# A change to a kernel

A Trainium2 kernel in raw Bass. Each change is traced through the code before it is run; then its result is given, and at the end why.

## The inputs

From the reference program:

~~~python
D_MODEL = 1024
BATCH = 1
SEQ = 1024
DEPTH = 1
DEC_BATCH = 1
DEC_SEQ = 256
PAST_LEN = 128
D_MIX = D_MODEL
HEAD_DIM = 64
D_ATTN = D_MIX // 2
N_HEADS = D_ATTN // HEAD_DIM
N_KV_HEADS = 2
Q_PER_KV = N_HEADS // N_KV_HEADS
D_KV = N_KV_HEADS * HEAD_DIM
D_CONV = D_MIX - D_ATTN
CONV_WIDTH = 31
CONV_PAD = CONV_WIDTH // 2
D_IN = D_ATTN + 2 * D_KV + 2 * D_CONV
N_EXPERTS = 16
CAPACITY_FACTOR = 2
D_EXPERT = D_MODEL
GRID_W = 64
ROPE_THETA = 10000.0
ROPE_AXIS_DIM = HEAD_DIM // 2
Q_BLOCK = 128
EPS = 1e-6
kernel_name = "hybrid_conformer_axialgqa_ec_moe_encoder"
_drawn_inputs = setup_inputs
def setup_inputs(seed: int = 0) -> dict:
    key = jax.random.key(seed)
    ks = jax.random.split(key, 24)
    f32 = jnp.float32
    nrm = lambda k, shape, sc: jax.random.normal(k, shape, f32) * sc
    D = D_MODEL
    return {
        "x_prompt": nrm(ks[0], (BATCH, SEQ, D), 1.0),
        "x_sample": nrm(ks[1], (DEC_BATCH, DEC_SEQ, D), 1.0),
        "c_prompt": nrm(ks[2], (BATCH, D), 1.0),
        "c_sample": nrm(ks[3], (DEC_BATCH, D), 1.0),
        "ada_w": nrm(ks[4], (DEPTH, D, 6 * D), 0.5 * D ** -0.5),
        "ada_b": nrm(ks[5], (DEPTH, 6 * D), 0.02),
        "norm_mix": 1.0 + nrm(ks[6], (DEPTH, D), 0.05),
        "w_in": nrm(ks[7], (DEPTH, D, D_IN), D ** -0.5),
        "q_norm": 1.0 + nrm(ks[8], (DEPTH, HEAD_DIM), 0.05),
        "k_norm": 1.0 + nrm(ks[9], (DEPTH, HEAD_DIM), 0.05),
        "conv_w": nrm(ks[10], (DEPTH, CONV_WIDTH, 1, D_CONV), CONV_WIDTH ** -0.5),
        "conv_b": nrm(ks[11], (DEPTH, D_CONV), 0.02),
        "conv_ln_g": 1.0 + nrm(ks[12], (DEPTH, D_CONV), 0.05),
        "conv_ln_b": nrm(ks[13], (DEPTH, D_CONV), 0.02),
        "w_out": nrm(ks[14], (DEPTH, D_MIX, D), D_MIX ** -0.5),
        "norm_ffn": 1.0 + nrm(ks[15], (DEPTH, D), 0.05),
        "w_router": nrm(ks[16], (DEPTH, D, N_EXPERTS), D ** -0.5),
        "w_gate": nrm(ks[17], (DEPTH, N_EXPERTS, D, D_EXPERT), D ** -0.5),
        "w_up": nrm(ks[18], (DEPTH, N_EXPERTS, D, D_EXPERT), D ** -0.5),
        "w_down": nrm(ks[19], (DEPTH, N_EXPERTS, D_EXPERT, D), D_EXPERT ** -0.5),
    }
def setup_inputs(seed=0):
    import zlib
    import numpy as np
    out = dict(_drawn_inputs(seed))
    spreads = {}
    factors = {'ada_b': 3.94,
     'norm_mix': 6.786,
     'q_norm': 8.0,
     'k_norm': 8.0,
     'conv_b': 8.0,
     'conv_ln_g': 7.046,
     'conv_ln_b': 8.0,
     'norm_ffn': 5.212}
    for name, (base, spread) in spreads.items():
        noise = np.random.default_rng([zlib.crc32(name.encode()), seed]).standard_normal(out[name].shape)
        drawn = base * np.exp(spread * noise) if base else spread * noise
        out[name] = __import__('jax').numpy.asarray(drawn.astype(out[name].dtype))
    for name, factor in factors.items():
        out[name] = (out[name] * factor).astype(out[name].dtype)
    return out
~~~

## The kernel

This version passes the check below. Parts that the changes do not touch are left out, as marked.

~~~python
from contextlib import ExitStack
import numpy as np
import concourse.bass as bass
from concourse import mybir
F32 = mybir.dt.float32
F32R = mybir.dt.float32r
U32 = mybir.dt.uint32
ACT = mybir.ActivationFunctionType
ALU = mybir.AluOpType
AX = mybir.AxisListType
P = 128
D = 1024
KC = D // P
SP_TOK, SS_TOK = 1024, 256
TOK = SP_TOK + SS_TOK
NT = TOK // P
NPAIR = NT // 2
HD = 64
NH = 8
NKV = 2
QPK = NH // NKV
DA = NH * HD
DKV = NKV * HD
DC = D - DA
CC = DC // P
TAPS = 31
# ... lines 27 to 30 left out
CAP_P = 2 * SP_TOK // NE
CAP_S = 2 * SS_TOK // NE
CAP = CAP_P + CAP_S
EPS = 1e-6
LOWEST = -1.0
A_PROMPT = PAD
A_SAMPLE = PAD + SP_TOK + 2 * PAD
# ... lines 38 to 46 stand in the diff
ADA_BLOCKS = 6 * D // ADA_BLOCK
ROW_C, ROW_NMIX, ROW_NFFN, ROW_CB, ROW_LG, ROW_LB, ROW_AB = 0, 16, 24, 32, 36, 40, 44
ROWS = ROW_AB + 48
def encoder_layer(nc, x_p, x_s, c_p, c_s, ada_w, ada_b, norm_mix, w_in, q_norm, k_norm, conv_w, conv_b,
                  ln_g, ln_b, w_out, norm_ffn, w_router, w_gate, w_up, w_down, rope_cos, rope_sin,
                  y_p, y_s):
    xn_p = nc.dram_tensor("xn_prompt", (SP_TOK, D), F32).ap()
# ... lines 54 to 56 left out
    Z1 = small + 16384
    Z2 = Z1 + 81920
    Z3 = Z2 + 93184
    at = {"small": small}
    def put(name, shape, dt, offset):
        return nc.alloc_sbuf_tensor_at(name, shape, dt, offset=offset)
# ... lines 63 to 69 left out
    ones = keep("ones", [P, P])
    cols = keep("cols", [P, ROWS])
    taps = keep("taps", [P, CC, TAPS])
# ... lines 73 to 84 left out
    eps_col = keep("eps_col", [P, 1])
# ... lines 86 to 109 left out
    v_one = put("v_one", [P, NT, NKV, HD + 1], F32, Z2 + 61440)
    a_t = put("a_t", [P, CC, A_ROW], F32, Z2 + 71680)
    junk = put("junk", [P, D], F32, Z3 + 4096)
    qk = [put(f"qk{i}", [P, 10, HD], F32, Z3 + 8192 + 2560 * i) for i in range(2)]
    sq = put("sq", [P, 10, HD], F32, Z3 + 13312)
    rot1 = sq
    rot2 = put("rot2", [P, 10, HD], F32, Z3 + 15872)
# ... lines 117 to 123 stand in the diff
    mix_t = put("mix_t", [P, CC, TOK], F32, Z1 + 57344)
# ... lines 125 to 133 stand in the diff
    h2_t = put("h2_t", [P, KC, 2 * P], F32, Z2 + 65536)
    w_hi = put("w_hi", [P, KC, D], F32R, Z2)
# ... lines 136 to 142 stand in the diff
    aff_s = put("aff_s", [NE, SS_TOK], F32, Z2 + 88064)
    top_p = put("top_p", [NE, 2, CAP_P], F32, Z2 + 89088)
    top_s = put("top_s", [NE, 2, CAP_S], F32, Z2 + 90112)
    idx_p = put("idx_p", [NE, CAP_P], U32, Z2 + 90624)
    idx_s = put("idx_s", [NE, CAP_S], U32, Z2 + 91136)
# ... lines 148 to 160 left out
    with ExitStack() as ctx:
        two = [ctx.enter_context(nc.psum_tensor(f"banks{2 * i}", [P, 2, 512], F32)) for i in range(4)]
        def bank(k):
            return two[k // 2][:, k % 2, :]
        def sem(name):
            return ctx.enter_context(nc.semaphore(name))
# ... lines 167 to 175 left out
        fills_made = sem("fills_made")
# ... lines 177 to 187 left out
        x_squared = sem("x_squared")
# ... lines 189 to 192 left out
        t_free = [sem(f"t_free{i}") for i in range(2)]
# ... lines 194 to 203 left out
        rot1_ready = sem("rot1_ready")
        rot2_ready = sem("rot2_ready")
        rotated = sem("rotated")
        high_ready = sem("high_ready")
# ... lines 208 to 214 stand in the diff
        probs_ready = sem("probs_ready")
        turned = sem("turned")
        turn_bank_free = sem("turn_bank_free")
# ... lines 218 to 222 left out
        mean_ready = sem("mean_ready")
        centred = sem("centred")
        squared = sem("squared")
        var_ready = sem("var_ready")
        root_ready = sem("root_ready")
        inv_ready = sem("inv_ready")
        scaled = sem("scaled")
        conv_out = sem("conv_out")
# ... lines 231 to 282 left out
        n_turns = [0]
# ... lines 284 to 295 left out
        def group(p):
            return 1 if p == NPAIR - 1 else 0
# ... lines 298 to 309 left out
        STEPS = sum(ph[2] for ph in phases)
# ... lines 311 to 317 left out
        def last_tile(i, l, first):
            j, t0, _, s0 = phases[i]
            if first:
# ... lines 321 to 334 stand in the diff
            for r, src, n in ((ROW_C, c_p[0], KC), (ROW_C + KC, c_s[0], KC), (ROW_NMIX, norm_mix[0], KC),
                              (ROW_NFFN, norm_ffn[0], KC), (ROW_CB, conv_b[0], CC), (ROW_LG, ln_g[0], CC),
                              (ROW_LB, ln_b[0], CC), (ROW_AB, ada_b[0], 6 * KC)):
# ... lines 338 to 360 left out
            sp.wait_ge(qkv_ready, 2 * NT - 4)
            for b in range(ADA_FIRST, ADA_BLOCKS):
                i = b - ADA_FIRST
                if i == 1:
                    sp.wait_ge(qkv_ready, 2 * NT)
                if i >= 4:
# ... lines 367 to 372 stand in the diff
            down_view = w_down[0].rearrange("e (k q) (s n) -> e s q k n", q=P, n=MC)
            for p in range(NPAIR):
                if p == 0:
                    sp.wait_ge(conv_out, 3 * CC)
                    sp.wait_ge(out_copied, STEPS + 1)
# ... lines 378 to 391 left out
            sp.wait_ge(mix_ready, NT)
# ... lines 393 to 408 left out
        def _(pool):
            pool.memset(ident[:, :], 0.0).then_inc(ident_made, 1)
            pool.memset(ones[:, :], 1.0).then_inc(fills_made, 1)
            pool.memset(eps_col[:, :], EPS).then_inc(fills_made, 1)
# ... lines 413 to 415 left out
            pool.memset(a_t[:, :, 0:A_PROMPT], 0.0).then_inc(fills_made, 1)
            pool.memset(a_t[:, :, A_PROMPT + SP_TOK:A_SAMPLE], 0.0).then_inc(fills_made, 1)
            pool.memset(a_t[:, :, A_SAMPLE + SS_TOK:A_ROW], 0.0).then_inc(fills_made, 1)
            pool.memset(v_one[:, :, :, HD:HD + 1], 1.0).then_inc(fills_made, 1)
            for q in range(NT):
# ... lines 421 to 424 left out
                pool.tensor_tensor(sq[:, :, :], qk[a][:, :, :], qk[a][:, :, :], ALU.mult).then_inc(sq_ready, 1)
# ... lines 426 to 434 left out
            for n in (n_turns[0] - 2, n_turns[0] - 1):
                pool.wait_ge(t_free[n % 2], n // 2 + 1)
# ... lines 437 to 444 left out
            j0, t0, _, _ = phases[0]
# ... lines 446 to 484 left out
            def expert(e, more):
# ... lines 486 to 495 left out
                pool.indirect_dma_start(y_s[0], bass.IndirectOffsetOnAxis(i_now[0:CAP_S, 3:4], axis=0), ye_s[:, :], None,
                                        compute_op=ALU.add).then_inc(scattered, 16)
# ... lines 498 to 503 left out
        def _(act):
            act.wait_ge(cols_ready, 1)
            act.activation(silu_c[:, :], cols[:, ROW_C:ROW_C + 2 * KC], ACT.Silu).then_inc(silu_ready, 1)
# ... lines 507 to 513 left out
            def square_x(p):
# ... lines 515 to 517 left out
                for a in range(2):
                    if p or a:
                        act.wait_ge(x_squared, 2 * p + a)
                    act.activation(junk[:, :], x_in[:, a, :], ACT.Square, accum_out=ss_x[:, a:a + 1]).then_inc(x_squared, 1)
                act.wait_ge(x_squared, 2 * p + 2)
                act.activation(rt_x[:, :], ss_x[:, :], ACT.Sqrt, scale=1.0 / D, bias=eps_col[:, :]).then_inc(x_root, 1)
            def x_out(p, i):
                n = turn_at["x", p] + i
                act.wait_ge(t_ready[n % 2], n // 2 + 1)
                for c in range(2):
                    k = 2 * i + c
                    last = act.activation(h_t[:, (p + 1) % 2, k, :], bank(n % 2)[:, 256 * c:256 * (c + 1)], ACT.Identity,
                                          scale=a1[:, k, group(p):group(p) + 1],
                                          bias=mod[:, SHIFT1 + k, group(p):group(p) + 1])
                last.then_inc(t_free[n % 2], 1)
# ... lines 533 to 544 left out
            def copies(p, a):
# ... lines 546 to 556 left out
                act.activation(rt_q[:, a, :], ss_q[:, a, :], ACT.Sqrt, scale=1.0 / HD, bias=eps_col[:, :]).then_inc(q_root, 1)
# ... lines 558 to 563 left out
            act.wait_ge(fills_made, 6)
# ... lines 565 to 587 left out
                copies(p, 0)
                copies(p, 1)
            copy_rows(ADA_FIRST)
# ... lines 591 to 598 stand in the diff
            act.sem_inc(turn_bank_free, 2)
            def exponent(n, h, nk):
                act.wait_ge(max_ready, n + 1)
                act.activation(probs[:, h % 2, 0:P * nk], two[h % 2][:, :, :].rearrange("p b n -> p (b n)")[:, 0:P * nk], ACT.Exp,
                               bias=negmax[:, h:h + 1]).then_inc(probs_ready, 1)
            def probs_out(n, h, nk):
                act.wait_ge(weighed, n + 1)
                for half in range(2):
                    act.wait_ge(turned, 2 * n + half + 1)
                    kk = nk // 2
                    act.activation(probs_t[:, kk * half:kk * half + kk, h, :],
                                   bank(4 + half)[:, 0:kk * P].rearrange("p (k q) -> p k q", k=kk), ACT.Copy).then_inc(turn_bank_free, 1)
            def mix_out(step, t, j):
                act.wait_ge(out_turned, step + 1)
# ... lines 613 to 631 stand in the diff
                act.activation(w_hi[:, k, :], w_out_sb[:, k, :], ACT.Copy).then_inc(w_hi_ready, 1)
            exponent(0, 0, phases[0][2])
            for i, (j, t0, nt, s0) in enumerate(phases):
                def soft(l, first, last):
                    n = (l + s0) * QPK
                    nxt_nk = nt if not last else phases[i + 1][2] if i + 1 < len(phases) else None
                    for h in range(QPK):
# ... lines 639 to 645 left out
                if t0 == 0:
                    steps_of(act, nt, soft)
                else:
                    soft(0, True, False)
                    high_weights(4 * j)
                    high_weights(4 * j + 1)
                    soft(1, False, True)
# ... lines 653 to 680 stand in the diff
                if q >= 2:
                    act.wait_ge(xn_stored[a], 16 * (q // 2))
                    act.wait_ge(t2_ready[1], 2 * ((q - 2) // 2) + 2)
                if q:
                    act.wait_ge(x1_recip, q)
                act.activation(xn2[:, a, :], x1[:, a, :], ACT.Square, accum_out=ss_x[:, 0:1]).then_inc(x1_squared, 1)
                act.wait_ge(x1_squared, q + 1)
                act.activation(rt_x[:, 0:1], ss_x[:, 0:1], ACT.Sqrt, scale=1.0 / D, bias=eps_col[:, :]).then_inc(x1_root, 1)
            def h2_out(p):
                if p:
                    act.wait_ge(logits_ready, p)
                for i in range(0, 4, 2):
                    n = 4 * p + i
                    act.wait_ge(t2_ready[n % 2], n // 2 + 1)
                    for c in range(2):
                        k = 2 * i + c
                        last = act.activation(h2_t[:, k, :], bank(4 + n % 2)[:, 256 * c:256 * (c + 1)], ACT.Identity,
                                              scale=a2[:, k, group(p):group(p) + 1],
                                              bias=mod[:, SHIFT2 + k, group(p):group(p) + 1])
# ... lines 700 to 712 left out
            def exp_logits(g, t0, t1):
                act.wait_ge(router_shifted, g + 1)
                act.activation(aff[:, t0:t1, :], aff[:, t0:t1, :], ACT.Exp).then_inc(router_exp, 1)
# ... lines 716 to 721 left out
            def y_out(e, half):
                act.wait_ge(y_turned, 2 * e + half + 1)
                act.sem_inc(act_steps, 1)
                act.activation(ye_p[:, 512 * half:512 * half + 512], bank(6), ACT.Copy,
                               scale=g_top_p[:, bass.ds(e, 1)]).then_inc(ye_ready, 1)
                act.activation(ye_s[:, 512 * half:512 * half + 512], bank(7)[0:CAP_S, :], ACT.Copy,
                               scale=g_top_s[0:CAP_S, bass.ds(e, 1)]).then_inc(ye_ready, 1)
            act.wait_ge(top_ready, 4)
            act.sem_inc(ye_ready, 1)
            with act.Fori(0, NE) as e:
                for m in range(KC):
                    act.wait_ge(gate_ready, e * KC + m + 1)
                    act.activation(sil[:, m % 2, :], bank(m % 2)[:, 0:CAP], ACT.Silu).then_inc(silu_done, 1)
# ... lines 735 to 738 left out
        def _(pe):
# ... lines 740 to 767 left out
            def turn_x(p, i):
                n = turn_at["x", p] + i
                pe.wait_ge(x_normed, 2 * p + 2)
                if n >= 2:
                    pe.wait_ge(t_free[n % 2], n // 2)
# ... lines 773 to 777 left out
            def turn_q(p, a, i):
                n = turn_at["q", p, a] + i
                pe.wait_ge(rotated, 2 * p + a + 1)
                pe.wait_ge(t_free[n % 2], n // 2)
# ... lines 782 to 784 left out
            def project_u(p, i, part):
                if i == 0 and part == 0:
                    for b in range(2):
                        n = turn_at["x", p] + 2 + b
                        pe.wait_ge(t_free[n % 2], n // 2 + 1)
# ... lines 790 to 810 left out
            pe.wait_ge(rows_copied, ADA_FIRST)
# ... lines 812 to 841 left out
            def mod_block2(b):
                i = b - ADA_FIRST
                prior = 1 + (ADA_FIRST - 1 - i % 4) // 3 if i % 4 < 3 else 0
                mod_block(b, ada2[i % 4], (i % 4, prior + i // 4 + 1))
            pe.wait_ge(u_gated, CC * NPAIR)
            mod_block2(ADA_FIRST)
            for a in range(2):
# ... lines 849 to 857 stand in the diff
                pe.wait_ge(diag_ready, 4 * n + 4)
                if n >= 2:
                    pe.wait_ge(gate_rows_copied, n - 1)
                for i in range(4):
# ... lines 862 to 870 stand in the diff
                    pe.wait_ge(probs_ready, n - 1)
                k0 = P * t0
                for c in range(0, P * nk, 512):
                    w = min(512, P * nk - c)
                    for part, ks in enumerate((k_hi, k_lo)):
# ... lines 876 to 878 left out
            def turn_probs(n, h, nk):
                pe.wait_ge(probs_ready, n + 1)
                kk = nk // 2
                for half in range(2):
                    pe.wait_ge(turn_bank_free, 2 * n + half + 1)
# ... lines 884 to 887 left out
            def weigh(n, step, h, j, t0, nk):
# ... lines 889 to 891 left out
                for k in range(nk):
                    last = pe.matmul(bank(6)[:, (HD + 1) * h:(HD + 1) * (h + 1)], probs_t[:, k, h, :], v_one[:, t0 + k, j, :],
                                     start=(k == 0), stop=(k == nk - 1))
                last.then_inc(weighed, 1)
            def turn_out(step):
                pe.wait_ge(out_divided, step + 2)
                pe.wait_ge(out_copied, step + 1)
                for c in range(2):
# ... lines 900 to 919 stand in the diff
            j0, t00, nt0, _ = phases[0]
            scores(0, 0, j0, t00, nt0, first=True)
            scores(1, 1, j0, t00, nt0, first=True)
            for i, (j, t0, nt, s0) in enumerate(phases):
                def attend(l, first, last):
                    step = l + s0
# ... lines 926 to 928 left out
                    for h in range(QPK):
# ... lines 930 to 934 left out
                        if h:
                            weigh(n + h - 1, step, h - 1, j, t0, nt)
                        elif behind is not None:
                            weigh(n - 1, step, QPK - 1, *behind)
                        if h == 2 and behind is not None:
                            turn_out(l + (s0 - 1))
                if t0 == 0:
# ... lines 942 to 960 stand in the diff
                attn, conv = tile_parts(mix_lo, c_lo, q)
                pe.wait_ge(s_lo_ready, q + 1)
                for k in range(KC):
                    high = s_hi[:, q % 2, k, :]
                    low = attn[:, k, :] if k < CC else conv[:, k - CC, :]
                    for i, (s, w) in enumerate(((high, w_hi), (high, w_lo), (low, w_hi))):
# ... lines 967 to 990 left out
            pe.wait_ge(root_ready, 3)
            pe.wait_ge(out_copied, STEPS + 1)
# ... lines 993 to 1027 left out
            pe.wait_ge(mix_gated, NT)
# ... lines 1029 to 1087 left out
        def _(dve):
            dve.wait_ge(cols_turned, 1)
            dve.tensor_copy(cols[:, :], bank(0)[:, 0:ROWS]).then_inc(cols_ready, 1)
            dve.tensor_copy(taps[:, :, :], bank(0)[:, 128:128 + CC * TAPS].rearrange("p (c t) -> p c t", c=CC)).then_inc(cols_ready, 1)
            dve.wait_ge(gains_loaded, 64)
            dve.tensor_scalar(gains[:, 0, :], gains[:, 0, :], HD ** -0.5, None, ALU.mult).then_inc(gains_scaled, 1)
            dve.wait_ge(gains_scaled, 1)
            dve.tensor_scalar(ngains[:, :, :], gains[:, :, :], -1.0, None, ALU.mult).then_inc(gains_scaled, 1)
            dve.wait_ge(gains_scaled, 2)
            for g in range(2):
# ... lines 1098 to 1103 left out
                for b in range(2):
                    dve.tensor_tensor(out_c[:, :, :, b], cos_sb[:, :, :], over_tiles(gain[:, :, b]), ALU.mult).then_inc(tables_ready, 1)
                dve.tensor_tensor(out_s[:, :, :, 0], sin_sb[:, :, :], over_tiles(ngain[:, :, 1]), ALU.mult).then_inc(tables_ready, 1)
                dve.tensor_tensor(out_s[:, :, :, 1], sin_sb[:, :, :], over_tiles(gain[:, :, 0]), ALU.mult).then_inc(tables_ready, 1)
            def norm_x(p):
                dve.wait_ge(x_root, p + 1)
                dve.reciprocal(rs_x[:, :], rt_x[:, :]).then_inc(x_recip, 1)
                dve.wait_ge(x_recip, p + 1)
                for a in range(2):
                    dve.tensor_scalar(x_in[:, a, :], x_in[:, a, :], rs_x[:, a:a + 1], None, ALU.mult).then_inc(x_normed, 1)
            norm_x(0)
            dve.wait_ge(rows_turned, ADA_FIRST)
            dve.wait_ge(cols_ready, 2)
            def mod_cols(c0, c1):
                bias = cols[:, ROW_AB + c0:ROW_AB + c1].unsqueeze(2).to_broadcast([P, c1 - c0, 2])
                dve.tensor_tensor(mod[:, c0:c1, :], bank(7)[:, 2 * c0:2 * c1].rearrange("p (c g) -> p c g", g=2), bias,
                                  ALU.add).then_inc(mod_ready, 1)
            mod_cols(0, GATE1)
            dve.wait_ge(mod_ready, 1)
            def scale_of(out, norm_row, scale_col):
                gain = cols[:, norm_row:norm_row + KC].unsqueeze(2).to_broadcast([P, KC, 2])
                dve.scalar_tensor_tensor(out=out[:, :, :], in0=mod[:, scale_col:scale_col + KC, :], scalar=1.0, in1=gain,
                                         op0=ALU.add, op1=ALU.mult).then_inc(scale_ready, 1)
            scale_of(a1, ROW_NMIX, SCALE1)
            dve.wait_ge(scale_ready, 1)
            def x_out(p, i):
# ... lines 1130 to 1136 left out
                last.then_inc(t_free[n % 2], 1)
            def low_out(p, a, i):
# ... lines 1139 to 1150 left out
                last.then_inc(t_free[n % 2], 1)
            def qk_norm(q):
                a = q % 2
                dve.wait_ge(sq_ready, q + 1)
                dve.tensor_reduce(ss_q[:, a, :], sq[:, :, :], AX.X, ALU.add).then_inc(sq_summed, 1)
                dve.wait_ge(q_root, q + 1)
                dve.reciprocal(rs_q[:, a, :], rt_q[:, a, :]).then_inc(q_recip, 1)
                dve.wait_ge(q_recip, q + 1)
                dve.tensor_tensor(qk[a][:, :, :], qk[a][:, :, :], rs_q[:, a, :].unsqueeze(2).to_broadcast([P, 10, HD]),
                                  ALU.mult).then_inc(q_normed, 1)
                dve.wait_ge(q_normed, q + 1)
                for g, h0, nh in ((0, 0, NH), (1, NH, NKV)):
                    tab = rope_c[:, q % 8, g:g + 1, :].to_broadcast([P, nh, HD])
                    dve.tensor_tensor(rot1[:, h0:h0 + nh, :], qk[a][:, h0:h0 + nh, :], tab, ALU.mult).then_inc(rot1_ready, 1)
                dve.wait_ge(rot1_ready, 2 * q + 2)
                dve.wait_ge(rot2_ready, q + 1)
                dve.tensor_tensor(qk[a][:, :, :], rot1[:, :, :], rot2[:, :, :], ALU.add).then_inc(rotated, 1)
            def gate_u(p, i):
                n = CC * p + i
# ... lines 1170 to 1216 stand in the diff
            scale_of(a2, ROW_NFFN, SCALE2)
            for n in range(4):
                if n >= 2:
                    dve.wait_ge(gate_rows_ready, n - 1)
                for i in range(4):
                    k = GATE1 + 4 * (n % 2) + i
                    dve.tensor_scalar(diag[:, n % 2, i, :], ident[:, :], mod[:, k, n // 2:n // 2 + 1], None, ALU.mult).then_inc(diag_ready, 1)
# ... lines 1224 to 1226 left out
                                  ALU.max, negate=True).then_inc(max_ready, 1)
            def divide(step):
                dve.wait_ge(weighed, step * QPK + 2 * QPK)
                o = bank(6)[:, 0:QPK * (HD + 1)].rearrange("q (h d) -> q h d", h=QPK)
# ... lines 1231 to 1288 stand in the diff
                if q >= 2:
                    dve.wait_ge(y_stored[a], 16 * (q // 2))
                    dve.wait_ge(xn2_ready, q - 1)
                g = group(q // 2)
                dve.tensor_tensor(x1[:, a, :], two[a][:, :, :].rearrange("p b n -> p (b n)"), gate1_row[:, g, :], ALU.mult).then_inc(mix_gated, 1)
            def norm_x1(q):
                a = q % 2
                dve.wait_ge(x1_root, q + 1)
                dve.reciprocal(rs_x[:, 0:1], rt_x[:, 0:1]).then_inc(x1_recip, 1)
                dve.wait_ge(x1_recip, q + 1)
                dve.tensor_scalar(xn2[:, a, :], x1[:, a, :], rs_x[:, 0:1], None, ALU.mult).then_inc(xn2_ready, 1)
# ... lines 1300 to 1311 left out
            def tile_low(q):
                dve.wait_ge(s_hi_ready, q + 1)
                attn, conv = tile_parts(mix_t, c_t, q)
                attn_lo, conv_lo = tile_parts(mix_lo, c_lo, q)
                dve.tensor_tensor(attn_lo, attn, s_hi[:, q % 2, 0:CC, :].bitcast(F32), ALU.subtract)
# ... lines 1317 to 1322 stand in the diff
            tile_low(2)
            norm_x1(0)
            gate_mix(1)
# ... lines 1326 to 1336 left out
            def shift_logits(g, t0, t1):
                dve.wait_ge(logits_turned, g + 1)
                lg = bank(7)[:, NE * t0:NE * t1].rearrange("p (t e) -> p t e", e=NE)
                dve.tensor_reduce(smx[:, 0, t0:t1], lg, AX.X, ALU.max).then_inc(router_max, 1)
# ... lines 1341 to 1343 left out
            def affinities(g, t0, t1):
                dve.wait_ge(router_exp, g + 1)
                dve.tensor_reduce(smx[:, 1, t0:t1], aff[:, t0:t1, :], AX.X, ALU.add).then_inc(router_sum, 1)
                dve.wait_ge(router_sum, g + 1)
                dve.reciprocal(smx[:, 2, t0:t1], smx[:, 1, t0:t1]).then_inc(router_inv, 1)
                dve.wait_ge(router_inv, g + 1)
                dve.tensor_tensor(aff[:, t0:t1, :], aff[:, t0:t1, :], smx[:, 2, t0:t1].unsqueeze(2).to_broadcast([P, t1 - t0, NE]),
                                  ALU.mult).then_inc(aff_ready, 1)
# ... lines 1352 to 1366 left out
            for r in range(CAP_P // 8):
# ... lines 1368 to 1382 left out
                if r == 13:
                    dve.wait_ge(aff_turned, 2)
                    dve.tensor_copy(aff_s[:, :], bank(7)[0:NE, 256:256 + SS_TOK]).then_inc(aff_copied, 1)
# ... lines 1386 to 1400 left out
            def token_out(e, k):
# ... lines 1402 to 1404 left out
                dve.tensor_scalar(xe_t[:, k, CAP_P:CAP], b[:, CAP_P:CAP], a2[:, k, 1:2], mod[:, SHIFT2 + k, 1:2],
                                  ALU.mult, ALU.add).then_inc(x_scaled, 1)
            def expert(e, more):
                for m in range(KC):
                    dve.wait_ge(silu_done, KC * e + m + 1)
                    dve.wait_ge(up_ready, KC * e + m + 1)
                    dve.tensor_tensor(hid[:, m, :], sil[:, m % 2, :], bank(2 + m % 2)[:, 0:CAP], ALU.mult).then_inc(hid_ready, 1)
# ... lines 1412 to 1449 left out
~~~

## The check

Each version is built for the chip and then run in the instruction-level simulator with its race detector on. The run must end, and the outputs must be finite and agree with the reference within bounds. A version can fail by a data race, a semaphore race, a deadlock, NaN or inf, wrong values, a read of memory that it has not written, or a refusal by the build. The simulator fills memory that was never written with NaN and refuses most reads of bytes that still belong to an earlier tile.

## Change 1, to the kernel above

~~~diff
--- before.py
+++ after.py
@@ -38,9 +38,10 @@
 A_LEN = A_SAMPLE + SS_TOK + PAD
 A_ROW = A_LEN + 4
 C_SAMPLE = SP_TOK + 2 * PAD
-C_LEN = C_SAMPLE + SS_TOK
-TAPS_FIRST = 7
-TAPS_STEP = (TAPS - TAPS_FIRST) // (SP_TOK // P)
+SPANS = ((0, SP_TOK // 2), (SP_TOK // 2, SP_TOK // 2), (C_SAMPLE, SS_TOK))
+SPAN = SP_TOK // 2
+STEP_TAPS = (2, 3)
+BEFORE = tuple(TAPS - n * (SP_TOK // P) for n in STEP_TAPS)
 SHIFT1, SCALE1, GATE1, SHIFT2, SCALE2, GATE2 = (i * KC for i in range(6))
 ADA_BLOCK = 512
 ADA_FIRST = 2 * D // ADA_BLOCK
@@ -117,7 +118,7 @@
     sig = put("sig", [P, 2, 2 * P], F32, Z3 + 18432)
     ada2 = [put(f"ada2_{i}", [P, KC, ADA_BLOCK], F32, o) for i, o in enumerate((Z1, Z1 + 32768, Z1 + 49152, Z1 + 65536))]
     diag = put("diag", [P, 2, 4, P], F32, Z1 + 32768)
-    c_t = put("c_t", [P, CC, C_LEN], F32, Z3)
+    c_t = [put(f"c_t{i}", [P, CC, n], F32, Z3 + 8192 * i) for i, (_, n) in enumerate(SPANS)]
     w_out_sb = put("w_out_sb", [P, KC, D], F32, Z1)
     probs = put("probs", [P, 2, SP_TOK], F32, Z1 + 32768)
     probs_t = put("probs_t", [P, KC, QPK, P], F32, Z1 + 40960)
@@ -125,9 +126,9 @@
     q_now = put("q_now", [P, 2, P], F32R, Z1 + 77824)
     out_rows = put("out_rows", [P, QPK, HD], F32, Z1 + 78848)
     rsum = put("rsum", [P, QPK, 1], F32, Z1 + 79872)
-    sq_c = [put(f"sq_c{i}", [P, CC, 512], F32, o) for i, o in enumerate((Z1 + 45056, Z1 + 32768))]
-    rt_c = put("rt_c", [P, 512], F32, Z1 + 53248)
-    rs_c = put("rs_c", [P, 512], F32, Z1 + 55296)
+    sq_c = [put(f"sq_c{i}", [P, CC, SPANS[i][1]], F32, o) for i, o in enumerate((Z1 + 16384, Z1 + 45056, Z2 + 88064))]
+    rt_c = [put(f"rt_c{i}", [P, SPANS[i][1]], F32, o) for i, o in enumerate((Z1 + 24576, Z1 + 53248, Z2 + 92160))]
+    rs_c = [put(f"rs_c{i}", [P, SPAN], F32, o) for i, o in enumerate((Z1 + 26624, Z1 + 55296))]
     x_again = put("x_again", [P, 2, D], F32, Z1 + 32768)
     x1 = put("x1", [P, 2, D], F32, Z1 + 40960)
     xn2 = put("xn2", [P, 2, D], F32, Z1 + 49152)
@@ -136,7 +137,7 @@
     w_lo = put("w_lo", [P, KC, D], F32R, Z1)
     s_hi = put("s_hi", [P, 2, KC, P], F32R, Z2 + 73728)
     mix_lo = put("mix_lo", [P, CC, TOK], F32R, Z1 + 57344)
-    c_lo = put("c_lo", [P, CC, C_LEN], F32R, Z3)
+    c_lo = [put(f"c_lo{i}", [P, CC, n], F32R, Z3 + 8192 * i) for i, (_, n) in enumerate(SPANS)]
     logits_t = put("logits_t", [NE, TOK], F32, Z2 + 81920)
     aff = put("aff", [P, NT, NE], F32, Z2 + 87040)
     aff_p = put("aff_p", [NE, SP_TOK], F32, Z1 + 77824)
@@ -208,7 +209,7 @@
         diag_ready = sem("diag_ready")
         gate_rows_ready = sem("gate_rows_ready")
         gate_rows_copied = sem("gate_rows_copied")
-        conv_done = [sem(f"conv_done{c}") for c in range(CC)]
+        conv_done = [[sem(f"conv_done{s}_{c}") for c in range(CC)] for s in range(len(SPANS))]
         q_copied = sem("q_copied")
         scores_ready = sem("scores_ready")
         max_ready = sem("max_ready")
@@ -321,14 +322,11 @@
                 pj, pt0, pnt, _ = phases[i - 1]
                 return s0 - 1, pt0 + pnt - 1, pj
             return l + (s0 - 1), l + (t0 - 1), j
-        SPANS = ((0, 512), (512, 512), (C_SAMPLE, SS_TOK))
-        MEAN_BANK = (1, 1, 0)
-        VAR_BANK = (3, 1, 2)
+        MEAN_BANK = (0, 1, 3)
+        VAR_BANK = (1, 1, 3)
         def tile_parts(t_mix, t_c, q):
-            o = C_SAMPLE + P * (q % 2) if group(q // 2) else P * q
-            return t_mix[:, :, P * q:P * (q + 1)], t_c[:, :, o:o + P]
-        def conv_slices(c, k):
-            return a_t[:, c, k:k + C_LEN]
+            o = P * (q % (SPAN // P))
+            return t_mix[:, :, P * q:P * (q + 1)], t_c[q // (SPAN // P)][:, :, o:o + P]
         block = ctx.enter_context(nc.Block())
         @block.sync
         def _(sp):
@@ -367,6 +365,7 @@
                     sp.wait_ge(rows_ready, b - 3)
                 sp.dma_start(ada2[i % 4][:, :, :], ada_view[b]).then_inc(ada_loaded[i % 4], 16)
             sp.wait_ge(rows_ready, ADA_FIRST + 5)
+            sp.wait_ge(conv_out, CC)
             sp.dma_start(w_out_sb[:, :, :], w_out[0].rearrange("(k q) n -> q k n", q=P)).then_inc(w_out_loaded, 16)
             gate_view = w_gate[0].rearrange("e (k q) (s n) -> e s q k n", q=P, n=MC)
             up_view = w_up[0].rearrange("e (k q) (s n) -> e s q k n", q=P, n=MC)
@@ -591,8 +590,27 @@
             for a in range(2):
                 for i in range(3):
                     high_out(NPAIR - 1, a, i)
+            def squares(s):
+                for c in range(CC):
+                    act.wait_ge(centred, CC * s + c + 1)
+                    act.activation(sq_c[s][:, c, :], c_t[s][:, c, :], ACT.Square).then_inc(squared, 1)
+            def root(s):
+                n = SPANS[s][1]
+                act.wait_ge(var_ready, s + 1)
+                act.activation(rt_c[s][:, :], bank(VAR_BANK[s])[:, 0:n], ACT.Sqrt, scale=1.0 / DC, bias=eps_col[:, :]).then_inc(root_ready, 1)
+            def silu_span(s):
+                for c in range(CC):
+                    act.wait_ge(scaled, CC * s + c + 1)
+                    act.activation(c_t[s][:, c, :], c_t[s][:, c, :], ACT.Silu, scale=cols[:, ROW_LG + c:ROW_LG + c + 1],
+                                   bias=cols[:, ROW_LB + c:ROW_LB + c + 1]).then_inc(conv_out, 1)
             for b in range(ADA_FIRST + 1, ADA_BLOCKS):
                 copy_rows(b)
+                if b == ADA_FIRST + 3:
+                    squares(0)
+                if b == ADA_FIRST + 4:
+                    root(0)
+                if b == ADA_FIRST + 6:
+                    silu_span(0)
             for n in range(4):
                 act.wait_ge(gate_rows_ready, n + 1)
                 act.activation(gate1_row[:, n // 2, 512 * (n % 2):512 * (n % 2) + 512], bank(2 + n % 2), ACT.Copy).then_inc(gate_rows_copied, 1)
@@ -613,19 +631,6 @@
                 act.sem_inc(act_steps, 1)
                 act.activation(mix_t[:, 2 * j:2 * j + 2, bass.ds(t * P, P)], bank(7)[:, 0:2 * P].rearrange("p (c q) -> p c q", c=2),
                                ACT.Copy).then_inc(out_copied, 1)
-            def squares(s):
-                o, n = SPANS[s]
-                if s == 2:
-                    act.wait_ge(var_ready, 1)
-                for c in range(CC):
-                    act.wait_ge(centred, CC * s + c + 1)
-                    act.activation(sq_c[s % 2][:, c, 0:n], c_t[:, c, o:o + n], ACT.Square).then_inc(squared, 1)
-            def root(s):
-                n = SPANS[s][1]
-                act.wait_ge(var_ready, s + 1)
-                if s:
-                    act.wait_ge(inv_ready, s)
-                act.activation(rt_c[:, 0:n], bank(VAR_BANK[s])[:, 0:n], ACT.Sqrt, scale=1.0 / DC, bias=eps_col[:, :]).then_inc(root_ready, 1)
             def high_weights(k):
                 act.wait_ge(w_out_loaded, 16)
                 act.wait_ge(q_copied, SP_TOK // P * NKV * QPK)
@@ -653,28 +658,23 @@
                     high_weights(4 * j + 2)
                     high_weights(4 * j + 3)
                     if j == 0:
-                        squares(0)
-            root(0)
+                        squares(1)
             mix_out(*last_tile(len(phases) - 1, phases[-1][2], False))
-            squares(1)
+            root(1)
             squares(2)
-            root(1)
             root(2)
-            for s, (o, n) in enumerate(SPANS):
-                for c in range(CC):
-                    act.wait_ge(scaled, CC * s + c + 1)
-                    act.activation(c_t[:, c, o:o + n], c_t[:, c, o:o + n], ACT.Silu, scale=cols[:, ROW_LG + c:ROW_LG + c + 1],
-                                   bias=cols[:, ROW_LB + c:ROW_LB + c + 1]).then_inc(conv_out, 1)
             def tile_high(q):
                 if q >= 2:
                     act.wait_ge(mix_ready, q - 1)
                 act.wait_ge(out_copied, STEPS + 1)
-                act.wait_ge(conv_out, CC * (q // 4 + 1))
+                act.wait_ge(conv_out, CC * (q // (SPAN // P) + 1))
                 attn, conv = tile_parts(mix_t, c_t, q)
                 act.activation(s_hi[:, q % 2, 0:CC, :], attn, ACT.Copy)
                 act.activation(s_hi[:, q % 2, CC:KC, :], conv, ACT.Copy).then_inc(s_hi_ready, 1)
             tile_high(0)
             tile_high(1)
+            silu_span(1)
+            silu_span(2)
             def norm2(q):
                 a = q % 2
                 act.wait_ge(x1_ready, q + 1)
@@ -849,9 +849,26 @@
                 for i in range(3):
                     turn_q(NPAIR - 1, a, i)
             pe.wait_ge(qkv_copied, 2 * NT)
+            def mean(s):
+                for c in range(CC):
+                    pe.wait_ge(conv_done[s][c], TAPS)
+                    last = pe.matmul(bank(MEAN_BANK[s])[:, 0:SPANS[s][1]], ones[:, :], c_t[s][:, c, :], start=(c == 0), stop=(c == CC - 1))
+                last.then_inc(mean_ready, 1)
+            def variance(s):
+                pe.wait_ge(squared, CC * (s + 1))
+                for c in range(CC):
+                    last = pe.matmul(bank(VAR_BANK[s])[:, 0:SPANS[s][1]], ones[:, :], sq_c[s][:, c, :], start=(c == 0), stop=(c == CC - 1))
+                last.then_inc(var_ready, 1)
+            last_turn = n_turns[0] - 1
             for b in range(ADA_FIRST + 1, ADA_BLOCKS):
                 mod_block2(b)
                 mod_turn(b - 1)
+                if b == ADA_FIRST + 2:
+                    for n in (last_turn - 1, last_turn):
+                        pe.wait_ge(t_free[n % 2], n // 2 + 1)
+                    mean(0)
+                if b == ADA_FIRST + 4:
+                    variance(0)
             mod_turn(ADA_BLOCKS - 1)
             pe.wait_ge(rows_copied, ADA_BLOCKS)
             for n in range(4):
@@ -862,9 +879,8 @@
                     last = pe.matmul(bank(2 + n % 2)[:, P * i:P * (i + 1)], ones[:, :], diag[:, n % 2, i, :], start=True, stop=True)
                 last.then_inc(gate_rows_ready, 1)
             pe.wait_ge(gate_rows_copied, 4)
-            last_turn = n_turns[0] - 1
-            for n in (last_turn - 1, last_turn):
-                pe.wait_ge(t_free[n % 2], n // 2 + 1)
+            pe.wait_ge(centred, CC)
+            pe.wait_ge(root_ready, 1)
             def scores(n, h, j, t0, nk, first=False):
                 pe.wait_ge(q_copied, n + 1)
                 if not first:
@@ -900,20 +916,6 @@
                     last = pe.transpose(bank(7)[:, P * c:P * (c + 1)],
                                         out_rows[:, 2 * c:2 * c + 2, :].rearrange("q h d -> q (h d)"), ident[:, :])
                 last.then_inc(out_turned, 1)
-            def mean(s):
-                o, n = SPANS[s]
-                if s:
-                    pe.wait_ge(centred, CC * s)
-                for c in range(CC):
-                    pe.wait_ge(conv_done[c], TAPS)
-                    last = pe.matmul(bank(MEAN_BANK[s])[:, 0:n], ones[:, :], c_t[:, c, o:o + n], start=(c == 0), stop=(c == CC - 1))
-                last.then_inc(mean_ready, 1)
-            def variance(s):
-                n = SPANS[s][1]
-                pe.wait_ge(squared, CC * (s + 1))
-                for c in range(CC):
-                    last = pe.matmul(bank(VAR_BANK[s])[:, 0:n], ones[:, :], sq_c[s % 2][:, c, 0:n], start=(c == 0), stop=(c == CC - 1))
-                last.then_inc(var_ready, 1)
             pe.sem_inc(weighed, QPK)
             pe.sem_inc(out_divided, 1)
             pe.sem_inc(out_copied, 1)
@@ -942,19 +944,18 @@
                     steps_of(pe, nt, attend)
                 elif j == 0:
                     attend(0, True, False)
-                    mean(0)
+                    pe.wait_ge(probs_ready, s0 * QPK)
+                    mean(1)
                     attend(1, False, True)
-                    mean(1)
+                    mean(2)
                 else:
                     attend(0, True, False)
-                    variance(0)
+                    variance(1)
                     attend(1, False, True)
             weigh(HEADS_ALL - 1, STEPS - 1, QPK - 1, *phases[-1][0:3])
+            turn_out(STEPS - 1)
+            variance(2)
             pe.wait_ge(probs_ready, HEADS_ALL)
-            mean(2)
-            turn_out(STEPS - 1)
-            variance(1)
-            variance(2)
             def project_out(q, half):
                 if q >= 2:
                     pe.wait_ge(mix_gated, q - 1)
@@ -1170,47 +1171,86 @@
                 dve.wait_ge(sig_ready, n + 1)
                 dve.tensor_tensor(a_t[:, i, a_cols(p):a_cols(p) + 2 * P], bank(2 + n % 2)[:, 0:256], sig[:, n % 2, :],
                                   ALU.mult).then_inc(u_gated, 1)
+            def tap(s, c, k):
+                o, n = SPANS[s]
+                if isinstance(k, int) and k == 0:
+                    dve.tensor_scalar(c_t[s][:, c, :], a_t[:, c, o:o + n], taps[:, c, 0:1], cols[:, ROW_CB + c:ROW_CB + c + 1],
+                                      ALU.mult, ALU.add).then_inc(conv_done[s][c], 1)
+                else:
+                    dve.wait_ge(conv_done[s][c], k)
+                    dve.scalar_tensor_tensor(out=c_t[s][:, c, :], in0=a_t[:, c, bass.ds(k + o, n)], scalar=taps[:, c, bass.ds(k, 1)],
+                                             in1=c_t[s][:, c, :], op0=ALU.mult, op1=ALU.add).then_inc(conv_done[s][c], 1)
+            def some_taps(s, first, last):
+                for i in range(first, last):
+                    tap(s, i % CC, i // CC)
+            def beside(p, first, last):
+                half = TAPS * CC // 2
+                if p >= NPAIR - 2:
+                    some_taps(0, half * (p - NPAIR + 2) + first, half * (p - NPAIR + 2) + last)
             x_out(0, 1)
             x_out(0, 3)
             for p in range(NPAIR):
                 if p + 1 < NPAIR:
                     norm_x(p + 1)
+                if p == NPAIR - 2:
+                    dve.wait_ge(x_squared, NT)
+                    dve.wait_ge(fills_made, 6)
                 gate_u(p, 0)
+                beside(p, 0, 8)
                 if p:
                     for i in range(3):
                         low_out(p - 1, 0, i)
+                beside(p, 8, 14)
                 gate_u(p, 1)
+                beside(p, 14, 22)
                 if p:
                     low_out(p - 1, 1, 0)
                     low_out(p - 1, 1, 1)
+                beside(p, 22, 26)
                 gate_u(p, 2)
                 if p:
                     low_out(p - 1, 1, 2)
+                beside(p, 26, 36)
                 if p + 1 < NPAIR:
                     x_out(p + 1, 1)
                 gate_u(p, 3)
+                beside(p, 36, 40)
                 if p + 1 < NPAIR:
                     x_out(p + 1, 3)
+                beside(p, 40, 48)
                 qk_norm(2 * p)
+                beside(p, 48, 58)
                 qk_norm(2 * p + 1)
+                beside(p, 58, 62)
             for a in range(2):
                 for i in range(3):
                     low_out(NPAIR - 1, a, i)
+            def centre(s):
+                dve.wait_ge(mean_ready, s + 1)
+                for c in range(CC):
+                    dve.scalar_tensor_tensor(out=c_t[s][:, c, :], in0=bank(MEAN_BANK[s])[:, 0:SPANS[s][1]], scalar=-1.0 / DC,
+                                             in1=c_t[s][:, c, :], op0=ALU.mult, op1=ALU.add).then_inc(centred, 1)
+            def scale_span(s):
+                n = SPANS[s][1]
+                dve.wait_ge(root_ready, s + 1)
+                if s == 2:
+                    dve.wait_ge(scaled, CC * s)
+                rs = rs_c[min(s, 1)]
+                dve.reciprocal(rs[:, 0:n], rt_c[s][:, :]).then_inc(inv_ready, 1)
+                dve.wait_ge(inv_ready, s + 1)
+                dve.wait_ge(squared, CC * (s + 1))
+                for c in range(CC):
+                    dve.tensor_tensor(c_t[s][:, c, :], c_t[s][:, c, :], rs[:, 0:n], ALU.mult).then_inc(scaled, 1)
             dve.wait_ge(u_gated, CC * NPAIR)
-            dve.wait_ge(fills_made, 6)
-            def tap(c, k, n):
-                dve.wait_ge(conv_done[c], n)
-                dve.scalar_tensor_tensor(out=c_t[:, c, :], in0=a_t[:, c, bass.ds(k, C_LEN)], scalar=taps[:, c, bass.ds(k, 1)],
-                                         in1=c_t[:, c, :], op0=ALU.mult, op1=ALU.add).then_inc(conv_done[c], 1)
             dve.wait_ge(rotated, NT)
             n = n_turns[0] - 1
             dve.wait_ge(t_ready[n % 2], n // 2 + 1)
-            for c in range(CC):
-                dve.tensor_scalar(c_t[:, c, :], conv_slices(c, 0), taps[:, c, 0:1], cols[:, ROW_CB + c:ROW_CB + c + 1],
-                                  ALU.mult, ALU.add).then_inc(conv_done[c], 1)
-            for k in range(1, TAPS_FIRST):
-                for c in range(CC):
-                    tap(c, k, k)
+            some_taps(1, 0, 20)
+            centre(0)
+            some_taps(1, 20, 44)
+            scale_span(0)
+            some_taps(1, 44, CC * BEFORE[0])
+            some_taps(2, 0, CC * BEFORE[1])
             dve.wait_ge(rows_turned, ADA_BLOCKS)
             mod_cols(GATE1, 6 * KC)
             dve.wait_ge(mod_ready, 2)
@@ -1231,58 +1271,38 @@
                 dve.reciprocal(rsum[:, :, :], o[:, :, HD:HD + 1]).then_inc(sums_inverted, 1)
                 dve.wait_ge(sums_inverted, step + 1)
                 dve.tensor_tensor(out_rows[:, :, :], o[:, :, 0:HD], rsum[:, :, :].to_broadcast([P, QPK, HD]), ALU.mult).then_inc(out_divided, 1)
-            def centre(s):
-                o, n = SPANS[s]
-                dve.wait_ge(mean_ready, s + 1)
-                for c in range(CC):
-                    dve.wait_ge(conv_done[c], TAPS)
-                    dve.scalar_tensor_tensor(out=c_t[:, c, o:o + n], in0=bank(MEAN_BANK[s])[:, 0:n], scalar=-1.0 / DC,
-                                             in1=c_t[:, c, o:o + n], op0=ALU.mult, op1=ALU.add).then_inc(centred, 1)
             maximum(0, 0, phases[0][2])
             maximum(1, 1, phases[0][2])
             for i, (j, t0, nt, s0) in enumerate(phases):
-                chunks = (2 * j, 2 * j + 1) if t0 == 0 else ()
                 def between(l, first, last):
                     n = (l + s0) * QPK
                     nxt_nk = nt if not last else phases[i + 1][2] if i + 1 < len(phases) else None
-                    def some(m):
-                        for c in chunks:
-                            k = l * TAPS_STEP + (TAPS_FIRST + m)
-                            tap(c, k, k)
+                    def step_tap(m):
+                        if t0 == 0 and m < STEP_TAPS[j]:
+                            for c in range(CC):
+                                tap(j + 1, c, l * STEP_TAPS[j] + (BEFORE[j] + m))
                     maximum(n + 2, 2, nt)
                     if not (first and i == 0):
                         divide(l + (s0 - 1))
-                    some(0)
+                    step_tap(0)
                     maximum(n + 3, 3, nt)
-                    some(1)
+                    step_tap(1)
                     if nxt_nk is not None:
                         maximum(n + 4, 0, nxt_nk)
-                    some(2)
+                    step_tap(2)
                     if nxt_nk is not None:
                         maximum(n + 5, 1, nxt_nk)
                 if t0 == 0:
                     steps_of(dve, nt, between)
                 elif j == 0:
                     between(0, True, False)
-                    centre(0)
+                    centre(1)
                     between(1, False, True)
-                    centre(1)
+                    centre(2)
                 else:
                     between(0, True, False)
                     between(1, False, True)
             divide(STEPS - 1)
-            centre(2)
-            for s in range(len(SPANS)):
-                n = SPANS[s][1]
-                o = SPANS[s][0]
-                dve.wait_ge(root_ready, s + 1)
-                if s:
-                    dve.wait_ge(scaled, CC * s)
-                dve.reciprocal(rs_c[:, 0:n], rt_c[:, 0:n]).then_inc(inv_ready, 1)
-                dve.wait_ge(inv_ready, s + 1)
-                dve.wait_ge(squared, CC * (s + 1))
-                for c in range(CC):
-                    dve.tensor_tensor(c_t[:, c, o:o + n], c_t[:, c, o:o + n], rs_c[:, 0:n], ALU.mult).then_inc(scaled, 1)
             def gate_mix(q):
                 a = q % 2
                 dve.wait_ge(mix_ready, q + 1)
@@ -1317,6 +1337,8 @@
                 dve.tensor_tensor(conv_lo, conv, s_hi[:, q % 2, CC:KC, :].bitcast(F32), ALU.subtract).then_inc(s_lo_ready, 1)
             tile_low(0)
             tile_low(1)
+            scale_span(1)
+            scale_span(2)
             dve.wait_ge(gate_rows_copied, 4)
             dve.wait_ge(scale_ready, 2)
             gate_mix(0)
~~~

### Trace

1. Hunks in order.
   - Constants: `SPANS`, `SPAN`=512, `STEP_TAPS`=(2,3), `BEFORE`=(15,7).
   - `c_t` and `c_lo` become three tiles at Z3, Z3+8192 and Z3+16384.
   - `sq_c` and `rt_c` get one tile per span; `rs_c` gets two.
   - `conv_done` becomes 3x4 semaphores. Mean banks are now 0,1,3 and variance banks 1,1,3. `tile_parts` is re-indexed.
   - SP gains `sp.wait_ge(conv_out, CC)` before `w_out_sb`.
   - ACT: span 0 runs between `copy_rows` calls, `squares(1)` in the j==0 sample phase, `silu_span(1)` and `silu_span(2)` after `tile_high(1)`.
   - PE: mean and variance of span 0 run in the ada loop; the others move.
   - DVE: the taps of span 0 go beside pairs 3 and 4; centring and scaling move.

2. Tap counts. `half` = 62 and the `beside` ranges run 0..62 without a gap, so pairs 3 and 4 give i=0..123, i.e. 31 taps on each of 4 channels. Span 1 gets `some_taps` 0..60 (15 each) and 8 steps of 2: 31. Span 2 gets 0..28 (7 each) and 8 steps of 3: 31. The wait `conv_done[s][c], k` equals the earlier increments: the first loop tap of span 1 is k=15, a middle one at l=4, m=1 is 24, the last is 30. Only the int k==0 takes the initialising branch, and l=0 gives k=15 or 7. `mean` waits for 31, which is reached.

3. Does span 0 read `a_t` before `gate_u` wrote it? The last column read is k+511, which is token k+496. Pair 3 does i=0..61, so k<=15 and token <=511: pairs 0 and 1 only. Pair 4 starts with k=15 and from k=16 needs pair 2. Later `gate_u` writes go to tokens 768 and up, disjoint from columns <=541. There is no printed `u_gated` wait before these reads on the same engine, and the VectorE page warns that same-engine read-after-write needs one. `gate_u` does wait `sig_ready, n+1`; its operands are the double-buffered `sig[:, n % 2]` and bank `2 + n % 2`, whose reuse requires the gate two earlier to be finished. `gate_u(4,0)` is n=16; pair 2 ends at n=11, so a wait for n<=14 covers it. `gate_u(3,0)`, n=12, covers n<=10, past pair 1's n=7. The producer waits stand in lines left out. The pads are covered by `fills_made` 6.

4. Does `c_t[0]` land on live bytes? It covers Z3..Z3+8192. `junk` is Z3+4096..8192; `dve.wait_ge(x_squared, NT)` waits for all ten Square writes. `qk` starts at Z3+8192, outside. The owner of Z3..Z3+4096, if any, is in lines left out. `c_t[1]` and `c_t[2]` overlay qk, sq, rot2 and sig, and their first tap follows `u_gated`, `rotated` and the last `t_ready`.

5. Span 0 chain. PE, at b=6, waits for both last `t_free` values before bank 0, so the turn banks 0 and 1 are free. The bank of `mod_block` is in lines left out; the waits around it (`u_gated` before, `rows_copied` before the gate rows) fit banks 2 and 3. DVE then does 20 taps, `centre(0)`, 24 taps, `scale_span(0)`. ACT does `squares(0)` after `copy_rows(7)`, `root(0)` after `copy_rows(8)`, `silu_span(0)` after `copy_rows(10)`. PE does `variance(0)` after `mod_turn(7)`, which needs only `copy_rows(7)`. No cycle: DVE reaches `scale_span(0)` without `rows_turned`.
   Scores reuse banks 0 and 1 only after `centred` 4 and `root_ready` 1.

6. Span 0 scratch is Z1+16384..28672. The ada2 slots are Z1..16384 and Z1+32768 up, so it lies between them. Earlier weights there were read by PE matmuls issued before `mean(0)`; the TensorE page says matmuls complete in program order, so `mean_ready` covers those reads. `w_out_sb` (Z1..32768) overlays the scratch: `conv_out` 4 implies `scaled` 4, hence inverse, root and variance are done. All ada loads precede that SP wait, so it cannot stall its own producers.

7. Are banks 1 and 3 free in the sample phases? With nk=2 the scores are 256 columns, touching banks 0 and 2 only. The last prompt reads of 1 and 3 are by exponents; `pe.wait_ge(probs_ready, s0 * QPK)` closes them before `mean(1)`. `mean(2)` in bank 3 follows it on PE. `variance(1)` waits `squared` 8, which follows `centred` 8, so bank 1 has been read; `variance(2)` waits 12, likewise for bank 3.

8. Scratch of spans 1 and 2. `sq_c[1]` at Z1+45056 is above the sample part of `probs_t` (40960+4096). Prompt `weigh` calls end inside `attend(0)`, before `mean(1)`, whose chain gates `squares(1)`. `sq_c[2]` is Z2+88064..92160 and `rt_c[2]` ends at 93184. `a_t` is 4*1344*4=21504 bytes, Z2+71680..93184, so they overlay channel 3. `centred` follows `mean_ready` 3, which required 31 taps on span 2; span 1 finished its taps before `mean(1)`. The overlay comes after the last `a_t` read.

9. Tail order. ACT: `root(1)`, `squares(2)`, `root(2)`, `tile_high(0)`, `tile_high(1)` (needing `conv_out` 4), `silu_span(1)`, `silu_span(2)`. DVE: `tile_low(0)`, `tile_low(1)`, `scale_span(1)`, `scale_span(2)`. PE `turn_out(STEPS - 1)` needs `divide(STEPS - 1)`, then `variance(2)` needs `squares(2)`. Everything each waits on comes earlier in another queue; `root(1)` uses `variance(1)` from the j==1 phase. `centre(2)` needs `mean(2)`, and DVE has issued the maxima and division that PE's `attend(1)` needs by then.

10. Removed waits. The old `inv_ready` wait before `root` guarded a shared `rt_c`; there are three tiles now. The old `var_ready` wait guarded a shared `sq_c`. `rs_c[1]` is shared by spans 1 and 2, and `scaled` 8 guards its rewrite. `centre` lost `conv_done`, but `mean_ready` implies it through PE.

11. `x1` and `xn2` overlay `sq_c[1]`, `rt_c[1]` and `rs_c[1]`. `gate_mix(0)` writes Z1+40960..45056, below them. `gate_mix(1)` follows `tile_low(2)`, whose `s_hi_ready` 3 follows `silu_span(2)` on ACT, so `scaled` 12. `norm2` is also behind `silu_span(2)` on ACT. `project_out` banks are guarded by `root_ready` 3.

12. `tile_parts`: q=3 gives tile 0 offset 384, q=4 tile 1 offset 0, q=9 tile 2 offset 128; the waits are 4, 8 and 12. `c_lo` overwrites in place after `s_hi_ready`, as each tile was already silu'd.

13. No fault follows from the printed lines. The riskiest access is the early `c_t[0]` tap over `junk` while pairs 3 and 4 still run; `dve.wait_ge(x_squared, NT)` closes it. The doubt left is Z3..Z3+4096 and the unprinted waits behind `sig_ready`. The forecast is a pass.

Verdict before the run: it passes the check (chance of passing: 82 in 100).

### Result

The version passed the check.

## Why change 1 passed

A near version deadlocked:

~~~text
DeadlockException: Deadlock detected!
simulate(): machine quiescent with 11 timeline(s) still parked — deadlock:
  Core 0: DVE waits for ACT, ACT waits for DVE.
  The program has branches, so an instruction said to be still to come may never run.
  Core 0: DVE is stuck at I-6454 (TensorTensor, kernel.py:1339): s_hi_ready (Sem182) is 0 and must be >= 1. ACT I-1532 (Activation, kernel.py:676) would add 1, but comes 3 instructions after I-1528, where ACT is stuck; 9 more instructions would add to it.
[cut]
~~~

From that version to this one:

~~~diff
--- before.py
+++ after.py
@@ -128,5 +128,5 @@
     rsum = put("rsum", [P, QPK, 1], F32, Z1 + 79872)
     sq_c = [put(f"sq_c{i}", [P, CC, SPANS[i][1]], F32, o) for i, o in enumerate((Z1 + 16384, Z1 + 45056, Z2 + 88064))]
-    rt_c = [put(f"rt_c{i}", [P, SPAN], F32, o) for i, o in enumerate((Z1 + 24576, Z1 + 53248))]
+    rt_c = [put(f"rt_c{i}", [P, SPANS[i][1]], F32, o) for i, o in enumerate((Z1 + 24576, Z1 + 53248, Z2 + 92160))]
     rs_c = [put(f"rs_c{i}", [P, SPAN], F32, o) for i, o in enumerate((Z1 + 26624, Z1 + 55296))]
     x_again = put("x_again", [P, 2, D], F32, Z1 + 32768)
@@ -592,5 +592,4 @@
                     high_out(NPAIR - 1, a, i)
             def squares(s):
-                n = SPANS[s][1]
                 for c in range(CC):
                     act.wait_ge(centred, CC * s + c + 1)
@@ -599,7 +598,5 @@
                 n = SPANS[s][1]
                 act.wait_ge(var_ready, s + 1)
-                if s == 2:
-                    act.wait_ge(inv_ready, s)
-                act.activation(rt_c[min(s, 1)][:, 0:n], bank(VAR_BANK[s])[:, 0:n], ACT.Sqrt, scale=1.0 / DC, bias=eps_col[:, :]).then_inc(root_ready, 1)
+                act.activation(rt_c[s][:, :], bank(VAR_BANK[s])[:, 0:n], ACT.Sqrt, scale=1.0 / DC, bias=eps_col[:, :]).then_inc(root_ready, 1)
             def silu_span(s):
                 for c in range(CC):
@@ -1239,6 +1236,6 @@
                 if s == 2:
                     dve.wait_ge(scaled, CC * s)
-                rt, rs = rt_c[min(s, 1)], rs_c[min(s, 1)]
-                dve.reciprocal(rs[:, 0:n], rt[:, 0:n]).then_inc(inv_ready, 1)
+                rs = rs_c[min(s, 1)]
+                dve.reciprocal(rs[:, 0:n], rt_c[s][:, :]).then_inc(inv_ready, 1)
                 dve.wait_ge(inv_ready, s + 1)
                 dve.wait_ge(squared, CC * (s + 1))
~~~

It holds because the square roots of spans 1 and 2 no longer share bytes. ACT issues `root(1)`, `squares(2)`, `root(2)`, then `tile_high(0)` and `tile_high(1)`. DVE issues `tile_low(0)`, `tile_low(1)`, and only then `scale_span(1)`. So nothing on ACT ahead of `tile_high(0)` may need `scale_span(1)`. In this version `root(2)` waits only for `var_ready` 3 and writes `rt_c[2]`, the new tile at `Z2 + 92160`.

The near version had two `rt_c` tiles, `rt_c[min(s, 1)]`, so span 2 rewrote span 1's roots behind `act.wait_ge(inv_ready, s)` with s=2. The second `inv_ready` increment is the reciprocal of `scale_span(1)`, behind `tile_low(0)` on DVE. `tile_low(0)` waits for `s_hi_ready` 1, which `tile_high(0)` gives, behind `root(2)` on ACT: a closed loop.

The message prints the DVE half: the stuck instruction waits for `s_hi_ready` at 0, and ACT's increment comes after I-1528. That I-1528 is `root(2)` is likely; its wait is cut off. The deciding rule comes from the code: each queue is stuck behind its own earlier wait.

The added 1024 bytes overlay the end of `a_t`; `mean_ready` 3 implies all 31 taps of span 2, so its last read is over.

The trace in hindsight. The forecast was right. Step 9 decided it with the two queue orders ("everything each waits on comes earlier in another queue"), together with step 10, which saw that the old `inv_ready` wait guarded a shared `rt_c` and that "there are three tiles now". Steps 3, 4 and 5 leaned on left-out lines: the producer waits behind `sig_ready`, the owner of Z3 to Z3+4096, and the bank of `mod_block`. The clean run settles these for the simulator; it settles nothing about the chip.

To carry over. When a step is moved ahead of work in another engine's queue, check each buffer-reuse wait that it carries: if the release stands behind an instruction that needs this queue's later output, the two engines lock, and a separate tile removes the wait.
